# A change to a kernel

A Trainium2 kernel in raw Bass. Each change is traced through the code before it is run; then its result is given, and at the end why.

## The inputs

From the reference program:

~~~python
D_MODEL = 1024
BATCH = 1
SEQ = 1024
DEPTH = 2
DEC_BATCH = 8
DEC_SEQ = 16
PAST_LEN = 256
CHUNK = 64
META = 16
N_HEADS = 16
HEAD_DIM = 64
N_KV_A = 2
WINDOW = 128
WIN_CHUNKS = WINDOW // CHUNK
N_KV_B = 1
N_IDX_HEADS = 8
IDX_DIM = 64
TOPK_MAX = 256
Q_BLOCK = 128
D_FF = 2816
CONV_W = 3
NUM_BUCKETS = 32
MAX_DISTANCE = 128
EPS = 1e-6
N_A = (DEPTH + 1) // 2
N_B = DEPTH // 2
QKV_A = (N_HEADS + 2 * N_KV_A) * HEAD_DIM
QKV_B = (N_HEADS + 2 * N_KV_B) * HEAD_DIM
IN_B = QKV_B + N_IDX_HEADS * IDX_DIM + IDX_DIM + N_IDX_HEADS
SPLIT_B = (N_HEADS * HEAD_DIM, (N_HEADS + N_KV_B) * HEAD_DIM, QKV_B,
           QKV_B + N_IDX_HEADS * IDX_DIM, QKV_B + N_IDX_HEADS * IDX_DIM + IDX_DIM)
kernel_name = "hybrid_swa_sink_dsa_convffn_stream_step"
_drawn_inputs = setup_inputs
def setup_inputs(seed: int = 0) -> dict:
    key = jax.random.key(seed)
    ks = jax.random.split(key, 32)
    f32 = jnp.float32
    nbuf = min(WINDOW, PAST_LEN)
    def nrm(k, shape, scale=1.0):
        return jax.random.normal(k, shape, f32) * scale
    return {
        "x_prompt": nrm(ks[0], (BATCH, SEQ, D_MODEL)),
        "x_sample": nrm(ks[1], (DEC_BATCH, DEC_SEQ, D_MODEL)),
        "cache_meta_k_a": nrm(ks[2], (N_A, DEC_BATCH, META, N_KV_A, HEAD_DIM)),
        "cache_meta_v_a": nrm(ks[3], (N_A, DEC_BATCH, META, N_KV_A, HEAD_DIM)),
        "cache_win_k_a": nrm(ks[4], (N_A, DEC_BATCH, nbuf, N_KV_A, HEAD_DIM)),
        "cache_win_v_a": nrm(ks[5], (N_A, DEC_BATCH, nbuf, N_KV_A, HEAD_DIM)),
        "cache_meta_k_b": nrm(ks[6], (N_B, DEC_BATCH, META, N_KV_B, HEAD_DIM)),
        "cache_meta_v_b": nrm(ks[7], (N_B, DEC_BATCH, META, N_KV_B, HEAD_DIM)),
        "cache_k_b": nrm(ks[8], (N_B, DEC_BATCH, PAST_LEN, N_KV_B, HEAD_DIM)),
        "cache_v_b": nrm(ks[9], (N_B, DEC_BATCH, PAST_LEN, N_KV_B, HEAD_DIM)),
        "cache_kidx_b": nrm(ks[10], (N_B, DEC_BATCH, PAST_LEN, IDX_DIM)),
        "state_conv": nrm(ks[11], (DEPTH, DEC_BATCH, CONV_W - 1, D_FF)),
        "meta_tokens": nrm(ks[12], (META, D_MODEL)),
        "rpe_table": nrm(ks[13], (NUM_BUCKETS, N_HEADS), 0.5),
        "g_attn": 1.0 + nrm(ks[14], (DEPTH, D_MODEL), 0.01),
        "g_ffn": 1.0 + nrm(ks[15], (DEPTH, D_MODEL), 0.01),
        "g_final": 1.0 + nrm(ks[16], (D_MODEL,), 0.01),
        "w_qkv_a": nrm(ks[17], (N_A, D_MODEL, QKV_A), D_MODEL ** -0.5),
        "sinks_a": nrm(ks[18], (N_A, N_HEADS), 0.5),
        "w_o_a": nrm(ks[19], (N_A, N_HEADS * HEAD_DIM, D_MODEL), (N_HEADS * HEAD_DIM) ** -0.5),
        "w_in_b": nrm(ks[20], (N_B, D_MODEL, IN_B), D_MODEL ** -0.5),
        "w_o_b": nrm(ks[21], (N_B, N_HEADS * HEAD_DIM, D_MODEL), (N_HEADS * HEAD_DIM) ** -0.5),
        "w_gate": nrm(ks[22], (DEPTH, D_MODEL, D_FF), D_MODEL ** -0.5),
        "w_up": nrm(ks[23], (DEPTH, D_MODEL, D_FF), D_MODEL ** -0.5),
        "conv_w": nrm(ks[24], (DEPTH, CONV_W, D_FF), CONV_W ** -0.5),
        "conv_b": nrm(ks[25], (DEPTH, D_FF), 0.01),
        "w_down": nrm(ks[26], (DEPTH, D_FF, D_MODEL), D_FF ** -0.5),
    }
def setup_inputs(seed=0):
    import zlib
    import numpy as np
    out = dict(_drawn_inputs(seed))
    spreads = {}
    factors = {'g_attn': 2.943, 'g_ffn': 2.876, 'g_final': 5.714, 'sinks_a': 7.798, 'conv_b': 3.336}
    for name, (base, spread) in spreads.items():
        noise = np.random.default_rng([zlib.crc32(name.encode()), seed]).standard_normal(out[name].shape)
        drawn = base * np.exp(spread * noise) if base else spread * noise
        out[name] = __import__('jax').numpy.asarray(drawn.astype(out[name].dtype))
    for name, factor in factors.items():
        out[name] = (out[name] * factor).astype(out[name].dtype)
    return out
~~~

## The kernel

This version passes the check below. Parts that the changes do not touch are left out, as marked.

~~~python
from contextlib import ExitStack
import numpy as np
import concourse.bass as bass
from concourse import mybir
F32 = mybir.dt.float32
F32R = mybir.dt.float32r
I32 = mybir.dt.int32
I16 = mybir.dt.int16
U16 = mybir.dt.uint16
BF16 = mybir.dt.bfloat16
ALU = mybir.AluOpType
ACT = mybir.ActivationFunctionType
P = 128
D_MODEL = 1024
SEQ = 1024
META = 16
DEC_BATCH = 8
# ... lines 18 to 21 left out
HEADS = 16
HD = 64
# ... lines 24 to 32 left out
BIG = 1e30
# ... lines 34 to 36 left out
MAIN = META + SEQ
# ... lines 38 to 40 left out
QT = SEQ // P
GA = 2 + MAIN + DEC_BATCH * (2 + DEC_SEQ)
BAND = 2 * P
FLEN = 384
SUB = DEC_BATCH * (2 + DEC_SEQ)
CW = META + BAND
# ... lines 47 to 78 left out
def build(nc, a, out):
    with ExitStack() as ctx:
        def sem(name):
            return ctx.enter_context(nc.semaphore(name))
# ... lines 83 to 103 left out
        ident = sb("ident", [P, P])
# ... lines 105 to 112 left out
        sinkn = sb("sink_neg", [P, HEADS])
        small = sb("small", [P, 64])
        rs_f = sb("final_scale", [P, 9])
        kth_c = sb("kth", [P, 4, 7])
        row15 = small[:, 0:HEADS]
# ... lines 118 to 125 stand in the diff
            sc_off[t] = off
            off += META + P * (t + 1)
        SCW = off
        hreg = region(
            FULL,
# ... lines 131 to 164 left out
        XH, XL = x12["xh"], x12["xl"]
        first = XL[:, :, META + 512:META + 512 + 288].bitcast(F32)
# ... lines 167 to 176 left out
        q, OH = x3["q"], x3["oh"]
# ... lines 178 to 201 left out
        tb = [psum(f"ps_tr{i}", [P, 512]) for i in range(2)]
# ... lines 203 to 278 left out
        def cols(t):
            return slice(META + P * t, META + P * (t + 1))
# ... lines 281 to 290 left out
        def plan(units, g0):
            steps, g = [], g0
            for n in range(len(units) + 3):
# ... lines 294 to 300 left out
                if 1 <= n <= len(units):
                    blocks = units[n - 1]["blocks"]
# ... lines 303 to 333 left out
        def units_b():
            us = []
            for b in [-1] + list(range(DEC_BATCH)):
                for p in range(2):
# ... lines 338 to 342 left out
                    else:
                        u["blocks"], u["w"] = [(0, 32), (32, P), (160, P)], 288
# ... lines 345 to 358 left out
        NP = QT * HEADS // 2
        LAG = 2
        def key_tiles(layer, t):
            return list(range(max(t - 1, 0), t + 1)) if layer == 0 else list(range(t + 1))
        def value_groups(layer, base):
            groups, load = [], {"dve": 0.0, "act": 0.0}
# ... lines 365 to 382 stand in the diff
        NV = [0, len(VG[0]), len(VG[0]) + len(VG[1])]
        def of_pair(layer, n):
            return [g for g in VG[layer] if g["n"] == n]
        def groups_to(layer, n):
            return NV[layer] + sum(g["n"] <= n for g in VG[layer])
        def thirds(gs):
            a, b = (len(gs) + 2) // 3, (2 * len(gs) + 2) // 3
            return gs[:a], gs[a:b], gs[b:]
        def finished(layer, j):
            g = VG[layer][j - 2 - NV[layer]] if j - 2 >= NV[layer] else None
            return g["n"] if g and g["last"] else None
        def out_bank(layer, n):
            return po if n % 2 == 0 or (layer and n >= 52) else near
        def pt_slot(layer, j):
            if layer == 0:
                k = j % 6
                return x12["pta"][:, k, :] if k < 3 else x4["pta_v"][:, k - 3, :] if k < 5 else x4["pta_s"][:]
            k = (j - NV[1]) % 7
            return hreg["ptb_a"][:, k, :] if k < 2 else hreg["ptb_b"][:, k - 2, :] if k < 5 else x4["ptb_x"][:, k - 5, :]
        SLOTS = (6, 7)
        def xcol(layer, t, r, i):
            if layer == 0:
                return (1 + 288 * r + P * (i - t + 1)) if t else (129 + 160 * r)
            if r == 0:
                return P * i
            near0 = P * (t + 1) + 2 * META
            if t == 0:
                return near0
            return near0 + P * (i - t + 1) if i >= t - 1 else near0 + BAND + P * i
        def meta_col(layer, t):
            return 257 if layer == 0 else P * (t + 1)
        def x_of(layer, n):
            if layer == 0:
                return x12["xa"][:, n % 3, :]
            return x12["xb"][:, n % 3, :] if n % 3 < 2 else x4["xb2"][:]
# ... lines 418 to 421 left out
        def x_keys(layer, t, r):
            a, b = x_span(layer, t, r)
            return (a, b) if layer else (a + (r == 0), b - (r == 1))
        def stat(k, n, r=None):
            o = 6 * k + 2 * (n % 3)
            return rreg["stats"][:, o:o + 2] if r is None else rreg["stats"][:, o + r:o + r + 1]
# ... lines 428 to 464 left out
        back = [sem(f"residual_back{i}") for i in range(KT)]
# ... lines 466 to 481 left out
        ctx_out = sem("conv_context_stores")
        p_sc = sem("pair_scores_done")
        p_far = sem("pair_far_min_done")
        p_meta = sem("pair_meta_min_done")
# ... lines 486 to 497 stand in the diff
        vbd_in = sem("meta_values_in")
        kbd_done = sem("meta_keys_done")
        mn = sb("row_min", [P, 4])
        rsum = sb("row_sum", [P, 4])
        rinv = sb("row_sum_inv", [P, 4])
# ... lines 503 to 526 left out
        def take_probs(eng, copy, s, units, pt, who, unit0):
            n = s["n"]
            for i, (g, i0, blocks) in enumerate(s["t"]):
# ... lines 530 to 532 left out
                eng.wait_ge(pe_tr, g + 1)
                if n >= 3:
                    eng.wait_ge(s_pv, unit0 + n - 2)
                bank, dst = tb[g % 2], pt(n - 1)
                if blocks[0][1] < P:
                    rows = blocks[0][1]
                    ins = copy(dst[0:rows, i0 * P:(i0 + 1) * P], bank[0:rows, 0:P])
                    if len(blocks) > 1:
                        ins = copy(dst[:, (i0 + 1) * P:(i0 + len(blocks)) * P], bank[:, P:len(blocks) * P])
                else:
                    ins = copy(dst[:, i0 * P:(i0 + len(blocks)) * P], bank[:, 0:len(blocks) * P])
                ins.then_inc(tr_out[g % 2], 1)
# ... lines 545 to 553 left out
        def pre_take_a(eng, copy, g, b, n, is_dve=False):
            if is_dve != (g % 2 == 0):
                return
            eng.wait_ge(pe_tr, g + 1)
            if b >= 2:
                eng.wait_ge(s_scores, 2 * (b - 2) + 4)
            copy(x4["kts_a"][:, b % 2, :], tb[g % 2][:, 0:320]).then_inc(tr_out[g % 2], 1)
        def wait_at(eng, s, value, per, i):
            if i is None:
                eng.wait_ge(s, value)
            else:
                eng.wait_ge(s, value + per * i)
# ... lines 566 to 584 left out
        def ffn_dve(dve, l, j0):
            F0 = l * FT
            ga, gb = x4["ga"], x4["gb"]
            gs = ga[:, 2 + MAIN:GA].rearrange("p (b w) -> p b w", b=DEC_BATCH)
# ... lines 589 to 593 left out
            def gate_take(F, u, j, i):
# ... lines 595 to 602 left out
                dve.tensor_tensor(gs[:, :, 2:], src[:, 2, MAIN - 2 * CH:MAIN - 2 * CH + SAMPLE]
                                  .rearrange("p (b t) -> p b t", b=DEC_BATCH), Rs, ALU.mult).then_inc(evac[j % 2], 1)
            def tap_first(F, u, j, i):
                cc, fs = convc[u], at_f(F, i)
                wait_at(dve, cc_done, 2 * F + 1, 4, i)
                dve.tensor_copy(gs[:, :, 0:2], cc[:, 0:16].rearrange("p (b w) -> p b w", b=DEC_BATCH)).then_inc(cc_done, 1)
# ... lines 609 to 612 left out
                dve.tensor_scalar(x4["ac"][:, 0:GA - 2], ga[:, 0:GA - 2], cc[:, 16:17], cc[:, 19:20],
                                  ALU.mult, ALU.add).then_inc(conv_step, 1)
            def tap_next(F, u, w, i):
                cc, ac = convc[u], x4["ac"][:, 0:GA - 2]
                wait_at(dve, conv_step, 3 * F + w, 6, i)
                dve.scalar_tensor_tensor(ac, ga[:, w:w + GA - 2], cc[:, 16 + w:17 + w], ac, ALU.mult, ALU.add).then_inc(conv_step, 1)
# ... lines 619 to 623 left out
            def up(F, u, j, i):
                wait_at(dve, gul_done, F, 2, i)
                wait_at(dve, mm_done, j + 1, 12, i)
                dve.tensor_tensor(c3(gb[:]), pse(j), c3(R[:]), ALU.mult).then_inc(evac[j % 2], 1)
# ... lines 628 to 633 left out
                dve.tensor_tensor(gv, gv, acs, ALU.mult).then_inc(prod_done, 1)
                wait_at(dve, guh_done, F + 1, 2, i)
                dve.tensor_tensor(x3["gu_lo"][:, u, :], gb[:], x3["gu_hi"][:, u, :].bitcast(F32),
                                  ALU.subtract).then_inc(gul_done, 1)
# ... lines 638 to 658 left out
        def take_ctx(eng, copy, g0, who):
            for gi in range(6):
# ... lines 661 to 664 left out
                eng.wait_ge(pe_tr, g + 1)
                copy(x3["ctx_rows"][:, 4 * gi * P:4 * gi * P + n], tb[g % 2][0:18, 0:n]).then_inc(tr_out[g % 2], 1)
# ... lines 667 to 716 left out
        def pre_take_b(eng, copy, g, b, n, is_dve=False):
            if is_dve != (g % 2 == 0):
                return
            eng.wait_ge(pe_tr, g + 1)
            if b >= 2:
                eng.wait_ge(s_scores, NU_A + 2 * (b - 2) + 4)
            copy(x4["kts_b"][:, b % 2, 0:272], tb[g % 2][:, 0:272]).then_inc(tr_out[g % 2], 1)
        block = ctx.enter_context(nc.Block())
        @block.sync
        def _(sp):
# ... lines 727 to 754 left out
            def store_ctx(l, g0):
                sp.wait_ge(tr_out[0], (g0 + 7) // 2)
                sp.wait_ge(tr_out[1], (g0 + 6) // 2)
                rows = x3["ctx_rows"]
                sp.dma_start(out[11][l, 0], rows[0:2, :]).then_inc(ctx_out, 16)
                sp.dma_start(out[17][l].rearrange("b w f -> (b w) f"), rows[2:18, :]).then_inc(ctx_out, 16)
            sp.dma_start(ident[:], a["c_ident"]).then_inc(ident_in, 16)
# ... lines 762 to 791 left out
            sp.dma_start(bias_dram.rearrange("h p f -> h p f"), x4["brow"][:].unsqueeze(1).to_broadcast([HEADS, P, FLEN])).then_inc(bias_out, 16)
# ... lines 793 to 850 left out
            for b in range(DEC_BATCH):
                r = slice(DEC_SEQ * b, DEC_SEQ * (b + 1))
                sp.dma_start(wk[b, keep:, :], x12["ktok"][r, 1, :]).then_inc(stores, 16)
                sp.dma_start(wv[b, keep:, :], rreg["vsam"][r, :]).then_inc(stores, 16)
# ... lines 855 to 950 left out
                tensor=bias_dram.tensor, offset=127, ap=[[FLEN - 1, P], [S, HEADS], [1, BAND]])).then_inc(bb_in, 16)
            sp.wait_ge(vbd_zero, 2)
            for r in range(2):
                sp.dma_start(rreg["vbd"][16 * r:16 * r + 16, 0, HD * r:HD * (r + 1)], kvtok[0:META, 9, HD:]).then_inc(vbd_in, 16)
            for b in range(3, DEC_BATCH):
                load_stream(b)
            for c in range(C_WOB + 3, C_FFB):
                if c == C_WOB + 5:
                    sp.wait_ge(p_pv, NV[2])
                    for m in range(KT):
                        sp.dma_start(h[:, m, :], park_dram[:, m * T:(m + 1) * T]).then_inc(back[m], 16)
                load_w(c)
            load_ffn(1, C_FFB)
            sp.wait_ge(mm_done, J_FIN - KT)
            gf = a["g_final"]
            sp.dma_start(x12["gfin"][:], bass.AP(tensor=gf.tensor, offset=0, ap=[[0, P], [1, D_MODEL]])).then_inc(gf_in, 16)
# ... lines 967 to 975 left out
        def _(pool):
            def split(c, n=P, waits=None):
# ... lines 978 to 982 left out
                pool.tensor_tensor(wlo[c % 3][:, :, 0:n], raw[c % 2][:, :, 0:n],
                                   whi[c % 3][:, :, 0:n].bitcast(F32), ALU.subtract).then_inc(w_split, 1)
# ... lines 985 to 992 left out
            def split_ffn(c0, m):
# ... lines 994 to 997 left out
                with pool.Fori(0, FT // 2 - 1) as i:
                    for k in range(6):
# ... lines 1000 to 1009 left out
                        pool.tensor_tensor(wlo[c % 3][:], raw[c % 2][:], whi[c % 3][:].bitcast(F32),
                                           ALU.subtract).then_inc(w_split, 1)
                for c in range(c0 + 64, c0 + 66):
                    split(c)
            def stage_rows(b, base, n):
# ... lines 1015 to 1020 left out
                rows = rreg["q_rows"][:, (b + 2) % 2, :]
# ... lines 1022 to 1027 left out
                for p in range(2):
                    i_rows = 2 * (b + 1) + p + (2 * (DEC_BATCH + 1) if base else 0)
                    if i_rows:
                        pool.wait_ge(s_qrows, i_rows)
                    r = slice(64 * p, 64 * p + 64)
                    if base:
                        pool.tensor_copy(rows[r, P * p:P * (p + 1)].rearrange("p (k t) -> p k t", k=KT), q[r, :, c]).then_inc(s_qrows, 1)
# ... lines 1035 to 1047 stand in the diff
                if n >= 3:
                    pool.wait_ge(p_tr, groups_to(0, n - 3))
                c0, step = (0, 545) if t else (128, 289)
                pool.tensor_copy(x12["xa"][:, n % 3, c0:c0 + step + 1:step], sinkn[:, 2 * pr:2 * pr + 2]).then_inc(p_sink, 1)
            def add_masks(n):
                t, pr = divmod(n, 8)
                comb = x12["comb"][:, n % 2, :]
                two = x12["bb"][:, 2 * pr:2 * pr + 2, :]
                if n >= 2:
                    pool.wait_ge(p_min, 2 * (NP + n - 2) + 2)
# ... lines 1058 to 1068 left out
                pool.tensor_tensor(dst, bias, mask.unsqueeze(1).to_broadcast([P, 2, mask.shape[1]]), ALU.add).then_inc(p_comb, 1)
# ... lines 1070 to 1075 left out
            pool.wait_ge(s_srow, 2)
            pool.wait_ge(s_zero, 1)
            for n, u in enumerate(UA):
                if u["kind"] == "stream" and u["g"] == 0:
                    stage_rows(u["b"], 0, n)
# ... lines 1081 to 1091 stand in the diff
                pool.wait_ge(evac[j % 2], j // 2 + 1)
                dst = x4["kt2"][:] if i == 5 else q[:, i - 6, :]
                pool.tensor_tensor(dst, dst, R[:], ALU.mult).then_inc(p_scaled, 1)
            for i, (kind, c0, n) in enumerate(proj_b):
                if i == 1:
# ... lines 1097 to 1104 left out
            pool.wait_ge(s_zero, 2)
            for n in range(NU_B):
                if n % 2 == 0:
                    stage_rows(UB[n]["b"], 1, n)
            pool.wait_ge(s_qrows, 4 * (DEC_BATCH + 1))
# ... lines 1110 to 1120 stand in the diff
        def _(pe):
            def tr_free(g):
                if g >= 2:
                    pe.wait_ge(tr_out[g % 2], g // 2)
            def gemm(c, j, x_hi, x_lo, n=P, gate=None):
# ... lines 1126 to 1129 left out
                for k in range(KT):
                    if gate is not None:
                        pe.wait_ge(xl_done, gate + k + 1)
                    for w, x in ((wh, x_hi), (wh, x_lo), (wl, x_hi)):
                        for m in range(NCH):
                            mm = pe.matmul(ps[j % 2][0:n, m, 0:CH], w[:, k, 0:n], x[:, k, m * CH:(m + 1) * CH],
                                           start=(k == 0 and w is wh and x is x_hi), stop=(k == KT - 1 and w is wl))
# ... lines 1137 to 1196 left out
            def attention(units, steps, scores, values):
                n_units = len(units)
                for s in steps:
# ... lines 1200 to 1205 left out
                    if s["ot"] is not None:
                        pr = units[n - 3]["pairs_before"]
                        tr_free(s["ot"])
                        pe.wait_ge(s_oout, scores["pair0"] + pr + 1)
                        pe.transpose(tb[s["ot"] % 2][:, 0:P], scores["op"][:, pr % 2, :], ident[:]).then_inc(pe_tr, 1)
                    if 2 <= n < n_units + 2:
# ... lines 1212 to 1214 left out
                        if u["first"] and scores["pair0"] + u["pairs_before"] >= 1:
                            pe.wait_ge(s_oout, scores["pair0"] + u["pairs_before"])
                        values(n - 2, u)
                    for g, i0, blocks in s["t"]:
# ... lines 1219 to 1221 left out
                        x = scores["x"](n - 1)
                        for i, (c, rows) in enumerate(blocks):
                            mm = pe.transpose(tb[g % 2][0:rows, i * P:(i + 1) * P], x[:, c:c + rows], ident[:])
                        mm.then_inc(pe_tr, 1)
            def prompt(layer, scores, values, meta_values, n_vbd):
# ... lines 1227 to 1239 stand in the diff
                    m = NP * layer + n
                    pe.wait_ge(p_ev[j % 2], j // 2 + 1)
# ... lines 1242 to 1256 stand in the diff
                    mm.then_inc(p_pv, 1)
                for n in range(NP + LAG):
# ... lines 1259 to 1268 stand in the diff
            pe.wait_ge(gains_in, 48)
            for k in range(KT):
                mm = pe.transpose(tb[0][:, k * 5:(k + 1) * 5], x3["grow"][:, k * P:(k + 1) * P], ident[0:5, 0:5])
            mm.then_inc(pe_tr, 1)
            for g in range(1, G_X):
                tt, kk = divmod(g - 1, 2)
# ... lines 1275 to 1277 left out
                for i in range(4):
                    k = 4 * kk + i
                    if tt < 9:
                        mm = pe.transpose(tb[g % 2][:, i * P:(i + 1) * P], x12["x_in"][:, tt, k * P:(k + 1) * P], ident[:])
                    else:
                        mm = pe.transpose(tb[g % 2][:, i * META:(i + 1) * META], x12["m_in"][:, k * P:(k + 1) * P], ident[0:META, 0:META])
                mm.then_inc(pe_tr, 1)
            def constants():
# ... lines 1286 to 1294 left out
                pe.matmul(tb[g % 2][0:HEADS, 0:FLEN], x3["tab"][:], x3["bsel"][:], start=True, stop=True).then_inc(pe_tr, 1)
# ... lines 1296 to 1315 left out
            pe.transpose(tb[g % 2][:, P:2 * P], x4["vf"][:, MAIN:MAIN + SAMPLE], ident[:]).then_inc(pe_tr, 1)
# ... lines 1317 to 1339 left out
            def pair_scores_a(n):
                t, pr = divmod(n, 8)
# ... lines 1342 to 1344 left out
                nw = BAND if t else P
# ... lines 1346 to 1379 left out
            pe.wait_ge(p_out, NP)
# ... lines 1381 to 1491 left out
            def pair_scores_b(n):
                t, pr = divmod(n, 8)
# ... lines 1494 to 1496 left out
                nw = BAND if t else P
# ... lines 1498 to 1502 left out
                if t < 3:
                    if n >= 2:
                        pe.wait_ge(p_min, 2 * (NP + n - 2) + 2)
                    if F:
                        far_part(0, F)
                else:
                    pe.wait_ge(p_min, 2 * (NP + n - 2) + 2)
# ... lines 1510 to 1514 left out
                    pe.wait_ge(p_min, 2 * (NP + n - 1) + 2)
                    if F > 512:
                        far_part(512, F)
                for r in range(2):
                    o_w = o + META * (r == 1 and t < 7)
                    mm = pe.matmul(far[r][:, o_w:o_w + nw], lhs[r], keys[r][:, META + F:META + F + nw], start=True, stop=True)
                if t < 7:
                    for r, o_m in ((0, o + nw), (1, o)):
# ... lines 1523 to 1529 stand in the diff
            def values_b(n, u):
                pt = x12["pts_b"][:, n % 2, :]
                b = u["b"]
                if b >= 0:
# ... lines 1534 to 1537 left out
                for i, ((_, rows), v) in enumerate(zip(u["blocks"], vs)):
                    mm = pe.matmul(o, pt[0:rows, i * P:(i + 1) * P], v, start=(i == 0), stop=(i == len(vs) - 1))
# ... lines 1540 to 1546 left out
            attention(UB, PLAN_B, {"pre": pre_b, "stream": stream_b, "op": rreg["opa"],
# ... lines 1548 to 1554 left out
            pe.wait_ge(p_out, 2 * NP)
# ... lines 1556 to 1567 left out
            for gi in range(18):
# ... lines 1569 to 1572 left out
                for i in range(4):
                    mm = pe.transpose(tb[g % 2][:, P * i:P * (i + 1)], h[:, 4 * kk + i, c], ident[:])
                mm.then_inc(pe_tr, 1)
        def take_rows(eng, copy, g):
            eng.wait_ge(pe_tr, g + 1)
            bank = tb[g % 2]
            if g == 0:
                src, dst = bank[:, 0:40].rearrange("p (k n) -> p k n", k=KT), gT[:]
            elif g < G_X:
                tt, kk = divmod(g - 1, 2)
                if tt < 9:
                    c = cols(tt) if tt < 8 else slice(MAIN, MAIN + SAMPLE)
                    src, dst = bank[:, :].rearrange("p (k n) -> p k n", k=4), h[:, 4 * kk:4 * kk + 4, c]
                else:
                    src = bank[:, 0:4 * META].rearrange("p (k n) -> p k n", k=4)
                    dst = h[:, 4 * kk:4 * kk + 4, 0:META]
            elif g < G_X + 2:
                src, dst = bank[:, 0:20 * FT].rearrange("p (f n) -> p f n", f=FT), convT[:, g - G_X]
            else:
                src, dst = bank[0:HEADS, 0:FLEN], x4["brow"][:]
            copy(dst, src).then_inc(tr_out[g % 2], 1)
        def take_pair_probs(eng, copy, layer, g):
            j, bank, slot = g["j"], tb[g["j"] % 2], pt_slot(layer, g["j"])
# ... lines 1596 to 1607 stand in the diff
            bank = tb[g % 2]
            if i < 2:
                ins = copy(x12["vtok"][:, 4 * i:4 * i + 4, :], bank[:, :].rearrange("p (k n) -> p k n", k=4))
            elif i == 2:
                copy(x12["vmeta"][:], bank[0:META, 0:P])
                ins = copy(rreg["vsam"][:], bank[:, P:2 * P])
            else:
                copy(x12["ktok"][:, 0:2, :], bank[:, 0:2 * P].rearrange("p (k n) -> p k n", k=2))
                ins = copy(x12["ktok"][0:META, 2, :], bank[0:META, 2 * P:3 * P])
            ins.then_inc(tr_out[g % 2], 1)
        @block.scalar
        def _(act):
            def copy(dst, src, scale=1.0):
                return act.activation(dst, src, ACT.Copy, scale=scale)
            def norm(m, j_prev):
# ... lines 1623 to 1634 left out
                for i in range(NCH if m < 4 else 0):
                    act.wait_ge(ss_done, 3 * m + i + 1)
                    act.activation(R[:, i * CH:(i + 1) * CH], tb[i % 2][:, 0:CH], ACT.Sqrt, bias=eps[:, 0:1]).then_inc(ss_out, 1)
            def attention(units, steps, x_of, w_of, op, out_lo, pt, pt_w, unit0, pair0, pre):
                nu = len(units)
                for s in steps:
# ... lines 1641 to 1643 left out
                    if s["ot"] is not None:
                        g, u = s["ot"], units[n - 3]
                        act.wait_ge(pe_tr, g + 1)
                        bank = tb[g % 2]
                        for p in range(2):
                            dst, src = stream_out(OH, u, p, bank)
                            if src is not None:
                                ins = copy(dst, src)
                        ins.then_inc(s_ohi, 1)
                    if n < nu:
# ... lines 1654 to 1657 left out
                        x = x_of(n)[:, 0:w_of(u)]
                        act.activation(x, x, ACT.Exp, bias=mn[:, n % 4:n % 4 + 1], scale=-1.0,
                                       accum_out=rsum[:, n % 4:n % 4 + 1]).then_inc(s_exp, 1)
                    if 2 <= n < nu + 2 and units[n - 2]["last"]:
                        u = units[n - 2]
                        pr = u["pairs_before"]
                        act.wait_ge(s_pv, unit0 + n - 1)
                        act.wait_ge(s_rinv, unit0 + n - 1)
                        i = (n - 2) % 4
                        copy(op[:, pr % 2, :].rearrange("p (a d) -> p a d", a=2),
# ... lines 1668 to 1683 stand in the diff
                    if layer == 0 and r == 0:
                        act.wait_ge(p_sink, n + 1)
                    a, b = x_span(layer, n // 8, r)
                    x = x_of(layer, n)[:, a:b]
                    act.activation(x, x, ACT.Exp, bias=stat(0, n, r), scale=-1.0, accum_out=stat(1, n, r)).then_inc(p_exp, 1)
                for n in range(NP + LAG):
                    parts = thirds(of_pair(layer, n - LAG)) if n >= LAG else ([], [], [])
                    part(parts[0])
                    if n < NP:
                        probs(n, 0)
                    part(parts[1])
# ... lines 1695 to 1702 stand in the diff
            act.wait_ge(tr_out[1], G_X // 2)
            act.wait_ge(dve_setup, 3)
            norm(0, 0)
            for g in range(G_X, G_LOAD):
                take_rows(act, copy, g)
# ... lines 1708 to 1711 left out
            attention(UA, PLAN_A, lambda n: x12["xs_a"][:, n % 3, :], lambda u: u["w"] + 1, rreg["opa"], XL,
# ... lines 1713 to 1728 left out
            def take_cached(b):
# ... lines 1730 to 1733 left out
                copy(x3["kit_s"][:, b % 2, :], tb[g % 2][:, 0:PAST]).then_inc(tr_out[g % 2], 1)
# ... lines 1735 to 1755 left out
            def take_kv_b(g):
# ... lines 1757 to 1759 left out
                copy(hreg["kvtok"][:, k:k + m, :], tb[g % 2][:, 0:P * m].rearrange("p (k n) -> p k n", k=m)).then_inc(tr_out[g % 2], 1)
# ... lines 1761 to 1781 left out
        def _(dve):
            def copy(dst, src):
                return dve.tensor_copy(dst, src)
            def low_part(m, k):
                dve.wait_ge(xh_done, 8 * m + k + 1)
                g = gT[:, k, NORM_G[m]:NORM_G[m] + 1]
                dve.scalar_tensor_tensor(XL[:, k, :], h[:, k, :], g, XH[:, k, :].bitcast(F32),
                                         ALU.mult, ALU.subtract).then_inc(xl_done, 1)
# ... lines 1790 to 1816 left out
            def attention(units, steps, reduce_unit, out_lo, pt, unit0, pair0, pre, between=None):
                nu = len(units)
                for s in steps:
# ... lines 1820 to 1827 left out
                    if 1 <= n <= nu:
                        i = (n - 1) % 4
                        dve.wait_ge(s_exp, unit0 + n)
                        if n >= 5:
                            dve.wait_ge(s_oout, pair0 + units[n - 5]["pairs_before"] + (1 if units[n - 5]["last"] else 0))
                        dve.reciprocal(rinv[:, i:i + 1], rsum[:, i:i + 1]).then_inc(s_rinv, 1)
                    if s["ot"] is not None:
                        g, u = s["ot"], units[n - 3]
                        dve.wait_ge(s_ohi, pair0 + u["pairs_before"] + 1)
                        bank = tb[g % 2]
                        for p in range(2):
                            dst, src = stream_out(out_lo, u, p, bank)
                            hi, _ = stream_out(OH, u, p, bank)
                            if src is not None:
                                ins = dve.tensor_tensor(dst, src, hi.bitcast(F32), ALU.subtract)
                        ins.then_inc(tr_out[g % 2], 1)
                    take_probs(dve, copy, s, units, pt, "dve", unit0)
                    if between is not None:
# ... lines 1846 to 1855 stand in the diff
                            take_pair_probs(dve, copy, layer, g)
                        if finished(layer, g["j"]) is not None:
                            finish(finished(layer, g["j"]))
                for n in range(NP + LAG):
                    parts = thirds(of_pair(layer, n - LAG)) if n >= LAG else ([], [], [])
                    if n < NP:
                        if n >= 3:
                            dve.wait_ge(p_tr, groups_to(layer, n - 3))
# ... lines 1864 to 1867 left out
                    part(parts[0])
                    if 1 <= n <= NP:
                        dve.wait_ge(p_exp, 2 * (NP * layer + n))
                        dve.reciprocal(stat(2, n - 1), stat(1, n - 1)).then_inc(p_rinv, 1)
                    if n < NP and layer == 1:
                        reduce_near(n, 0)
                    part(parts[1])
                    if n < NP:
# ... lines 1876 to 1891 left out
            dve.tensor_tensor(sinkn[:], row15, sinkn[:], ALU.subtract).then_inc(s_srow, 1)
            dve.tensor_tensor(srow[:, :, 2], srow[:, :, 1], srow[:, :, 0], ALU.subtract).then_inc(s_srow, 1)
            for i, (kind, c0, _) in enumerate(proj_a):
# ... lines 1895 to 1897 left out
                if kind == "k":
                    dve.tensor_tensor(c3(x4["kt0"][0:64, :]), src[0:64], c3(R[0:64, :]), ALU.mult)
                    ins = dve.tensor_tensor(c3(x4["kt1"][64:128, :]), src[64:128], c3(R[64:128, :]), ALU.mult)
                elif kind == "v":
                    ins = dve.tensor_tensor(c3(x4["vf"][:]), src, c3(R[:]), ALU.mult)
                else:
                    ins = dve.scalar_tensor_tensor(c3(q[:, c0 // P, :]), src, -HD ** -0.5, c3(R[:]), ALU.mult, ALU.mult)
                ins.then_inc(evac[j % 2], 1)
# ... lines 1906 to 1912 left out
            dve.memset(rreg["vbd"][:], 0.0).then_inc(vbd_zero, 1)
            dve.memset(rreg["q_rows"][:], 0.0).then_inc(s_zero, 1)
            ca = x12["ca"]
            dve.memset(x4["sbias_a"][:, :, 0:META], 0.0).then_inc(ca_done, 1)
            dve.memset(OH[:, :, T - 2:T].bitcast(F32), 0.0).then_inc(pad_done, 1)
            dve.wait_ge(ca_done, 1)
            dve.wait_ge(sb_in, 16 * 32)
            def mask_window():
                dve.wait_ge(ca_in, 80)
                dve.memset(ca[:, :, BAND:BAND + 2 * META], 0.0).then_inc(ca_done, 1)
                dve.memset(first[0:64, :, 64:P], BIG).then_inc(ca_done, 1)
                dve.memset(first[0:64, :, CW - P + META + 64:288], BIG).then_inc(ca_done, 1)
# ... lines 1925 to 1935 left out
            def reduce_pair_a(n, r):
                t, pr = divmod(n, 8)
# ... lines 1938 to 1943 left out
                dve.tensor_tensor_reduce(x_of(0, n)[:, a:b], far[r][:, o:o + w], bias, 1.0,
                                         sinkn[:, 2 * pr + r:2 * pr + r + 1], ALU.add, ALU.min, stat(0, n, r)).then_inc(p_min, 1)
# ... lines 1946 to 1953 left out
            dve.tensor_tensor(c3(x4["kit"][0:72, :]), pse(J_PB)[0:72], c3(R[0:72, :]), ALU.mult).then_inc(evac[J_PB % 2], 1)
            dve.wait_ge(parked, 16)
            dve.wait_ge(ctx_out, 32)
            def take_qi(i):
# ... lines 1958 to 1965 left out
                dve.tensor_tensor(c3(dst[:]), pse(j), c3(R[:]), ALU.mult).then_inc(evac[j % 2], 1)
# ... lines 1967 to 1970 left out
            for par in range(2):
# ... lines 1972 to 1976 left out
                dve.tensor_scalar(kitok[:, 5 * par:5 * par + n, HD:], src[:, :, HD:], wi_scale, None, ALU.mult).then_inc(tr_out[g % 2], 1)
            dve.memset(x4["kit"][64:128, :], 0.0).then_inc(ki_zero, 1)
            take_qi(1)
            def add_scores(n):
# ... lines 1981 to 1985 left out
                if hd == 0:
                    dve.tensor_scalar(dst, src, w, None, ALU.mult).then_inc(ix_acc, 1)
                else:
                    dve.wait_ge(ix_acc, n - 5)
                    dve.scalar_tensor_tensor(dst, src, w, dst, ALU.mult, ALU.add).then_inc(ix_acc, 1)
# ... lines 1991 to 1999 left out
            for b in range(DEC_BATCH):
# ... lines 2001 to 2003 left out
                dve.tensor_scalar(x, x, x3["wi_rows"][:, b:b + 1], None, ALU.mult).then_inc(ix_acc, 1)
# ... lines 2005 to 2011 left out
            def done(ins):
                ins.then_inc(srch, 1)
# ... lines 2014 to 2030 left out
            for c in range(6):
                ins = dve.memset(inadm[c], -BIG)
# ... lines 2033 to 2045 left out
            def flip(fill):
                for c in range(7):
                    x = search_cols(c)
                    ins = dve.tensor_scalar(x, x, sign[:, c:c + 1], None, ALU.mult)
                done(ins)
                for c in range(6):
                    ins = dve.memset(inadm[c], fill)
                done(ins)
            def bits(view, kind, top, rounds, unroll):
                for k in range(unroll + 1):
                    ins = dve.memset(bv[:, k:k + 1], 2.0 ** (top - k))
# ... lines 2057 to 2059 left out
                with dve.Fori(0, rounds) as i:
                    for j in range(unroll):
                        wait_at(dve, cand_new, CAND[kind] + j, unroll, i)
                        dve.tensor_scalar(above, candm, bv[:, j + 1:j + 2], None, ALU.subtract).then_inc(srch, 1)
# ... lines 2064 to 2066 left out
                        dve.scalar_tensor_tensor(candm, pred, bv[:, j:j + 1], above, ALU.mult, ALU.add).then_inc(cand_new, 1)
                    wait_at(dve, cand_new, CAND[kind] + unroll, unroll, i)
                    dve.tensor_scalar(bv, bv, 2.0 ** -unroll, None, ALU.mult).then_inc(srch, 1)
# ... lines 2070 to 2076 left out
            for c in range(7):
                ins = dve.scalar_tensor_tensor(low_kept(c), high_half(c), high[:, c:c + 1], low_half(c), ALU.is_equal, ALU.mult)
# ... lines 2079 to 2093 left out
            def mask_step(c, k, start):
# ... lines 2095 to 2099 left out
                if k == 0:
                    dve.tensor_scalar(x, x, sign[:, c:c + 1], None, ALU.mult).then_inc(srch, 1)
# ... lines 2102 to 2108 left out
                elif k == 3:
                    dve.tensor_scalar(A, x, t1, None, ALU.is_equal)
                    dve.tensor_tensor(n1, K_[:, c:c + 1], cnt[:, c:c + 1], ALU.subtract).then_inc(srch, 1)
                elif k == 4:
                    dve.tensor_tensor_scan(B, A, A, 0.0, ALU.add, ALU.bypass).then_inc(srch, 1)
                elif k == 5:
                    dve.scalar_tensor_tensor(A, B, n1, A, ALU.is_le, ALU.mult).then_inc(srch, 1)
                elif k == 6:
                    dve.scalar_tensor_tensor(A, x, t1, A, ALU.is_gt, ALU.add).then_inc(srch, 1)
                elif k == 7:
                    dve.tensor_scalar(x, A, -BIG, BIG, ALU.mult, ALU.add).then_inc(srch, 1)
# ... lines 2120 to 2130 left out
            dve.memset(rreg["vbd"][:], 0.0).then_inc(vbd_zero, 1)
            dve.memset(rreg["kbd"][:], 0.0).then_inc(kbd_done, 1)
            dve.memset(rreg["q_rows"][:], 0.0).then_inc(s_zero, 1)
# ... lines 2134 to 2136 left out
                dve.tensor_copy(rreg["kbd"][HD * r:HD * (r + 1), META * r:META * (r + 1)],
                                x4["kt2"][HD * r:HD * (r + 1), 0:META]).then_inc(kbd_done, 1)
            dve.memset(OH[:, :, T - 2:T].bitcast(F32), 0.0).then_inc(pad_done, 1)
# ... lines 2140 to 2148 left out
            def reduce_far_b(n, r):
# ... lines 2150 to 2158 left out
                dve.tensor_tensor_reduce(x_of(1, n)[:, x0:x0 + F], far[r][:, f0:f0 + F], mask_b(t)[:, META:META + F],
                                         1.0, BIG, ALU.add, ALU.min, stat(3, n, r)).then_inc(p_far, 1)
            def reduce_near_b(n, r):
# ... lines 2162 to 2170 left out
                c0, nw = (CW * r, CW) if t else (P + 144 * r, 144)
                x0 = far_keys(t) if r == 0 else w
                if t == 7:
                    x_m, x_w = (x0 + BAND, x0) if r == 0 else (x0, x0 + META)
                    c_m, c_w = (c0 + BAND, c0) if r == 0 else (c0, c0 + META)
                    dve.tensor_tensor_reduce(x[:, x_m:x_m + META], near[:, META * r:META * (r + 1)], comb[:, c_m:c_m + META],
                                             1.0, init, ALU.add, ALU.min, stat(3, n, r)).then_inc(p_meta, 1)
                    dve.wait_ge(p_meta, 2 * (n - 56) + r + 1)
                    x0, c0, nw = x_w, c_w, BAND
                dve.tensor_tensor_reduce(x[:, x0:x0 + nw], far[r][:, o:o + nw], comb[:, c0:c0 + nw],
                                         1.0, init, ALU.add, ALU.min, stat(0, n, r)).then_inc(p_min, 1)
# ... lines 2182 to 2195 left out
            for gi in range(18):
# ... lines 2197 to 2199 left out
                dve.scalar_tensor_tensor(x12["yt"][:, tt, 512 * kk:512 * (kk + 1)], tb[g % 2][:], rs_f[:, tt:tt + 1],
                                         x12["gfin"][:, 512 * kk:512 * (kk + 1)], ALU.mult, ALU.mult).then_inc(tr_out[g % 2], 1)
# ... lines 2202 to 2225 left out
~~~

## The check

Each version is built for the chip and then run in the instruction-level simulator with its race detector on. The run must end, and the outputs must be finite and agree with the reference within bounds. A version can fail by a data race, a semaphore race, a deadlock, NaN or inf, wrong values, a read of memory that it has not written, or a refusal by the build. The simulator fills memory that was never written with NaN and refuses most reads of bytes that still belong to an earlier tile.

## Change 1, to the kernel above

~~~diff
--- before.py
+++ after.py
@@ -118,8 +118,8 @@
         FULL = KT * T * 4
         rreg = region(4 * T + 56, [("rms_scale", [P, T], F32)],
                       [("q_rows", [P, 2, 2 * P], F32), ("opa", [P, 2, P], F32),
-                       ("vsam", [P, P], F32), ("vbd", [32, 2, P], F32), ("stats", [P, 24], F32)],
-                      [("skip_rows", [P, 2, 2 * P], F32), ("skip_opa", [P, 2, P], F32), ("kbd", [P, 32], F32)])
+                       ("vsam", [P, P], F32), ("vbd", [P, 2, P], F32), ("stats", [P, 24], F32)],
+                      [("skip_rows", [P, 2, 2 * P], F32), ("o_scaled", [P, 2, P], F32), ("kbd", [P, 32], F32)])
         R = rreg["rms_scale"]
         sc_off, off = {}, 0
         for t in range(2, QT):
@@ -365,18 +365,16 @@
             for n in range(NP):
                 t = n // 8
                 w = (272 if t else 144) if layer == 0 else width_b(t)
-                load["dve"] += 2 * (w + 230) + 450 + (layer and t >= 2) * 460 + (layer and t < 4) * 500
-                load["act"] += 2 * (0.85 * w + 470) + 275
-                blocks = [(r, i) for i in key_tiles(layer, t) for r in range(2)] + ["meta"]
+                load["dve"] += 2 * (w + 300) + 450 + (layer and t >= 2) * 460
+                load["act"] += 2 * (0.85 * w + 470)
+                blocks = [(r, i) for i in key_tiles(layer, t) for r in range(2)] + ["meta", "rinv"]
                 for b0 in range(0, len(blocks), 4):
                     part = blocks[b0:b0 + 4]
-                    nw = sum(b != "meta" for b in part)
-                    cost = {"dve": (170 + 135 * nw) * (nw > 0) + 260 * ("meta" in part),
-                            "act": (180 + 106 * nw) * (nw > 0) + 280 * ("meta" in part)}
+                    cost = {"dve": 165 + 132 * len(part), "act": 180 + 105 * len(part)}
                     who = min(cost, key=lambda e: load[e] + cost[e])
                     load[who] += cost[who]
                     groups.append({"n": n, "t": t, "blocks": part, "who": who, "j": base + len(groups),
-                                   "first": b0 == 0, "last": "meta" in part})
+                                   "first": b0 == 0, "last": "rinv" in part})
             return groups
         VG = [value_groups(0, 0)]
         VG.append(value_groups(1, len(VG[0])))
@@ -486,12 +484,12 @@
         p_min = sem("pair_row_min_done")
         p_exp = sem("pair_probs_done")
         p_rinv = sem("pair_row_sum_inverse_done")
-        p_norm = sem("pair_probs_scaled")
         p_tr = sem("pair_probs_transposed")
         p_ev = [sem("pair_probs_out0"), sem("pair_probs_out1")]
         p_pv = sem("pair_values_done")
         p_ohi = sem("pair_output_hi_done")
         p_out = sem("pair_output_lo_done")
+        p_mul = sem("pair_output_scaled")
         p_sink = sem("pair_sinks_set")
         p_comb = sem("pair_bias_plus_mask_done")
         vbd_zero = sem("meta_values_zeroed")
@@ -1035,13 +1033,14 @@
                     else:
                         pool.tensor_copy(rows.rearrange("p (g a k t) -> p g a k t", g=KV_A, a=2, t=DEC_SEQ)[r, :, p],
                                                q[r, :, c].rearrange("p (g k) t -> p g k t", g=KV_A)).then_inc(s_qrows, 1)
-            def norm_pair(layer, n):
-                t, m = n // 8, NP * layer + n
-                pool.wait_ge(p_rinv, m + 1)
-                for r in range(2):
-                    a, b = x_keys(layer, t, r)
-                    x = x_of(layer, n)[:, a:b]
-                    pool.tensor_scalar(x, x, stat(2, n, r), None, ALU.mult).then_inc(p_norm, 1)
+            def split_output(layer, n):
+                t, pr = divmod(n, 8)
+                m = NP * layer + n
+                o = rreg["o_scaled"][:, n % 2, :]
+                pool.wait_ge(p_mul, m + 1)
+                pool.tensor_copy(OH[:, pr, cols(t)], o).then_inc(p_ohi, 1)
+                pool.wait_ge(p_ohi, m + 1)
+                pool.tensor_tensor(XL[:, pr, cols(t)], o, OH[:, pr, cols(t)].bitcast(F32), ALU.subtract).then_inc(p_out, 1)
             def set_sinks(n):
                 t, pr = divmod(n, 8)
                 pool.wait_ge(p_sc, 1)
@@ -1081,11 +1080,11 @@
                     pool.wait_ge(s_qrows, 2 * (u["b"] + 2))
                 pool.wait_ge(pe_tr, UA[n - 3]["t_end"]) if n >= 3 else pool.wait_ge(mm_done, J_WOA)
                 pool.tensor_copy(x12["xs_a"][:, n % 3, 0:1], srow[:, u["g"], 2:3]).then_inc(s_sink, 1)
-            for n in range(NP + 1):
+            for n in range(NP + LAG + 1):
                 if n < NP:
                     set_sinks(n)
-                if n >= 1:
-                    norm_pair(0, n - 1)
+                if n >= LAG + 1:
+                    split_output(0, n - LAG - 1)
             split_ffn(C_FFA, 1)
             def scale_rows(i):
                 j = J_PB + i
@@ -1110,11 +1109,11 @@
             pool.wait_ge(bb_in, 16)
             pool.wait_ge(masks, 8)
             add_masks(0)
-            for n in range(NP + 1):
+            for n in range(NP + LAG + 1):
                 if n + 1 < NP:
                     add_masks(n + 1)
-                if n >= 1:
-                    norm_pair(1, n - 1)
+                if n >= LAG + 1:
+                    split_output(1, n - LAG - 1)
             split_ffn(C_FFB, 3)
             add_squares(4)
         @block.tensor
@@ -1227,13 +1226,18 @@
                 def transposes(g):
                     j, n, t = g["j"], g["n"], g["t"]
                     if g["first"]:
-                        pe.wait_ge(p_norm, 2 * (NP * layer + n) + 2)
+                        pe.wait_ge(p_exp, 2 * (NP * layer + n) + 2)
                     if j >= 2:
                         pe.wait_ge(p_ev[j % 2], j // 2)
                     x = x_of(layer, n)
                     for i, b in enumerate(g["blocks"]):
-                        c, rows = (meta_col(layer, t), 2 * META) if b == "meta" else (xcol(layer, t, *b), P)
-                        mm = pe.transpose(tb[j % 2][0:rows, P * i:P * (i + 1)], x[:, c:c + rows], ident[:])
+                        if b == "rinv":
+                            pe.wait_ge(p_rinv, NP * layer + n + 1)
+                            src = stat(2, n).unsqueeze(2).to_broadcast([P, 2, HD])
+                        else:
+                            c = meta_col(layer, t) if b == "meta" else xcol(layer, t, *b)
+                            src = x[:, c:c + P]
+                        mm = pe.transpose(tb[j % 2][:, P * i:P * (i + 1)], src, ident[:])
                     mm.then_inc(p_tr, 1)
                 def products(g):
                     j, n = g["j"], g["n"]
@@ -1242,15 +1246,15 @@
                     if g["first"]:
                         single = layer and n >= 52
                         if m >= 2 or single:
-                            pe.wait_ge(p_out, m if single else m - 1)
+                            pe.wait_ge(p_mul, m if single else m - 1)
                     bank, slot, tiles = out_bank(layer, n), pt_slot(layer, j), key_tiles(layer, g["t"])
                     for i, b in enumerate(g["blocks"]):
                         p = slot[:, P * i:P * (i + 1)]
                         if b == "meta":
                             if n == 0:
                                 pe.wait_ge(vbd_in, n_vbd)
-                            mm = pe.matmul(bank[:, 0:P], meta_values(n % 8), p[0:2 * META, :], start=False, stop=True)
-                        else:
+                            mm = pe.matmul(bank[:, 0:P], meta_values(n % 8), p, start=False, stop=True)
+                        elif b != "rinv":
                             r, tile = b
                             mm = pe.matmul(bank[HD * r:HD * (r + 1), 0:P], values(n % 8, tile), p,
                                            start=(tile == tiles[0]), stop=False)
@@ -1259,10 +1263,13 @@
                     if n < NP:
                         scores(n)
                     if n >= LAG:
-                        for g in of_pair(layer, n - LAG):
-                            transposes(g)
-                            if g["j"] - 2 >= NV[layer]:
-                                products(VG[layer][g["j"] - 2 - NV[layer]])
+                        gs = of_pair(layer, n - LAG)
+                        for i in range(0, len(gs), 2):
+                            for g in gs[i:i + 2]:
+                                transposes(g)
+                            for g in gs[i:i + 2]:
+                                if g["j"] - 2 >= NV[layer]:
+                                    products(VG[layer][g["j"] - 2 - NV[layer]])
                 for g in VG[layer][-2:]:
                     products(g)
             pe.wait_ge(ident_in, 16)
@@ -1523,7 +1530,7 @@
                         mm = pe.matmul(far[r][:, o_m:o_m + META], lhs[r], keys[r][:, 0:META], start=True, stop=True)
                 else:
                     if n == 56:
-                        pe.wait_ge(p_out, NP + 52)
+                        pe.wait_ge(p_mul, NP + 52)
                         pe.wait_ge(kbd_done, 3)
                     mm = pe.matmul(near[:, 0:2 * META], q[:, pr, cols(t)], rreg["kbd"][:], start=True, stop=True)
                 mm.then_inc(p_sc, 1)
@@ -1596,12 +1603,11 @@
             eng.wait_ge(p_tr, j + 1)
             if j - SLOTS[layer] >= NV[layer]:
                 eng.wait_ge(p_pv, j - SLOTS[layer] + 1)
-            nw = sum(b != "meta" for b in g["blocks"])
-            if nw:
-                ins = copy(slot[:, 0:P * nw], bank[:, 0:P * nw])
-            if g["last"]:
-                ins = copy(slot[0:2 * META, P * nw:P * (nw + 1)], bank[0:2 * META, P * nw:P * (nw + 1)])
-            ins.then_inc(p_ev[j % 2], 1)
+            old = VG[layer][j - SLOTS[layer] - NV[layer]] if j - SLOTS[layer] >= NV[layer] else None
+            if old and old["last"]:
+                eng.wait_ge(p_mul, NP * layer + old["n"] + 1)
+            w = P * len(g["blocks"])
+            copy(slot[:, 0:w], bank[:, 0:w]).then_inc(p_ev[j % 2], 1)
         def take_kv_a(eng, copy, g):
             eng.wait_ge(pe_tr, g + 1)
             i = g - G_KV_A
@@ -1668,16 +1674,10 @@
                              po[:, 0:HD].unsqueeze(1).to_broadcast([P, 2, HD]), rinv[:, i:i + 1]).then_inc(s_oout, 1)
                     take_probs(act, copy, s, units, pt, "act", unit0)
             def prompt(layer):
-                def finish(n):
-                    t, pr = divmod(n, 8)
-                    act.wait_ge(p_pv, groups_to(layer, n))
-                    copy(OH[:, pr, cols(t)], out_bank(layer, n)[:, 0:P]).then_inc(p_ohi, 1)
                 def part(gs):
                     for g in gs:
                         if g["who"] == "act":
                             take_pair_probs(act, copy, layer, g)
-                        if finished(layer, g["j"]) is not None:
-                            finish(finished(layer, g["j"]))
                 def probs(n, r):
                     m = NP * layer + n
                     act.wait_ge(p_min, 2 * m + r + 1)
@@ -1695,8 +1695,6 @@
                     if n < NP:
                         probs(n, 1)
                     part(parts[2])
-                for n in sorted({g["n"] for g in VG[layer][-2:] if g["last"]}):
-                    finish(n)
             for g in range(1, G_X, 2):
                 take_rows(act, copy, g)
             act.wait_ge(tr_out[0], (G_X + 1) // 2)
@@ -1846,10 +1844,14 @@
                         between(n)
             def prompt(layer, reduce_far, reduce_near, between=None):
                 def finish(n):
-                    t, pr = divmod(n, 8)
-                    dve.wait_ge(p_ohi, NP * layer + n + 1)
-                    dve.tensor_tensor(XL[:, pr, cols(t)], out_bank(layer, n)[:, 0:P],
-                                      OH[:, pr, cols(t)].bitcast(F32), ALU.subtract).then_inc(p_out, 1)
+                    m = NP * layer + n
+                    g = of_pair(layer, n)[-1]
+                    i = len(g["blocks"]) - 1
+                    dve.wait_ge(p_pv, g["j"] + 1)
+                    if m >= 2:
+                        dve.wait_ge(p_out, m - 1)
+                    dve.tensor_tensor(rreg["o_scaled"][:, n % 2, :], out_bank(layer, n)[:, 0:P],
+                                      pt_slot(layer, g["j"])[:, P * i:P * (i + 1)], ALU.mult).then_inc(p_mul, 1)
                 def part(gs):
                     for g in gs:
                         if g["who"] == "dve":
~~~

### Trace

1. Hunks in order.
 - Regions: `vbd` goes from 32 to 128 partitions; `skip_opa` becomes `o_scaled` [P,2,P].
 - `value_groups`: a block "rinv" follows "meta" in each pair, and costs change.
 - Semaphores: `p_norm` goes, `p_mul` comes.
 - Pool: `norm_pair` goes; `split_output` writes `OH` and `XL`, with loops up to `NP + LAG + 1`.
 - PE transposes: wait on `p_exp`, 128-column meta block, broadcast of `stat(2, n)`.
 - PE products: wait on `p_mul`, meta with K = 128, transposes and products in chunks of two.
 - Scores at n = 56: wait on `p_mul`.
 - `take_pair_probs`: one copy, plus a `p_mul` wait on slot reuse.
 - ACT: `finish` and its tail go. DVE: `finish` multiplies bank by slot into `o_scaled`.

2. Region bytes. `q_rows` 2048, `opa` 1024, `vsam` 512, `vbd` 1024 and `stats` 96 give 4704 per partition. The per-partition size of `vbd` was already 1024, so no offset moves. `o_scaled` lies at 2048..3071, exactly over `opa`. Could the first `finish` hit a decode read of `opa`? DVE's decode attention takes each output transpose after `s_ohi`, which follows `pe_tr`, so the reads are done. Closed.

3. Rows 32..127 of `vbd`. `dve.memset(rreg["vbd"][:], 0.0)` names the whole tensor, so it now zeroes 128 partitions. SP waits `vbd_zero, 2` before the layer 1 loads, and PE waits `vbd_in`. The layer 0 SP wait is left out. The new rows overlay `R`; the neighbouring `q_rows` memset already covered all partitions of `R`, and the waits in front are left out.

4. Meta columns. Layer 0, t = 0: 257..384, with the last sink at 417. Layer 0, t ≥ 1: 257..384 of 546. Layer 1, t = 0: 128..255, inside 288. The extra 96 columns are exponentials of head r = 1: finite, at most 1 and multiplied by zero rows. No NaN enters.

5. The "rinv" block. `stat(2, n)` broadcast to [P, 2, 64] transposes to rows 0..63 for head 0 and 64..127 for head 1, the same layout as `bank[HD * r:HD * (r + 1)]`. The scaling is per query and per head, as needed. The sink is in the sum through the exp's `accum_out`. Whether the builder takes a three-dimensional input to `pe.transpose` is not shown; the Trainium skill does not say. The slot dtype is not printed either.

6. Reuse of `stat(2, ·)`. Pair n+3 writes it at DVE trip n+4. DVE trip n+3 already waited `p_tr >= groups_to(layer, n)`. The last case is trip 64 overwriting pair 60: trip 63 waited `groups_to(60)`. Closed.

7. Group counts. Blocks per pair are 2·tiles + 2. Layer 0: 4 at t = 0 and 6 later, so 1 or 2 groups. Layer 1: 4, 6, 8, 10, 12, 14, 16, 18, so 1, 2, 2, 3, 3, 4, 4, 5 groups. Counts are even, so "meta" and "rinv" share a group and `mm` exists for `p_pv`.

8. Deadlock in layer 0 at t = 0? Pool trip k runs `set_sinks(k)`, then `split_output(k-3)`. The matching `finish(k-3)` comes at DVE trip k+1, in part 0, before that trip's `p_exp` wait. It needs products of k-3, issued after transposes of k-1, which need exp(k-1) and reciprocal(k-1). All of these are earlier. At t ≥ 1, `finish(k-3)` is at DVE trip k, part 1, needing exp(k-1). No cycle. Layer 1: `add_masks(k)` comes after `split_output(k-5)`, whose multiply is at DVE trip k-1 at latest. No cycle.

9. Chunked PE order with one bank, n ≥ 52. Let L be the last group of n-1. PE runs transposes L+1, L+2; products up to L; later products(L+1), waiting `p_mul` for n-1. DVE issues `finish(n-1)` after group L+2, whose transpose is already out. At t = 7 groups L+1 and L+2 are both in part 0. Closes. Scores at 56 wait `p_mul, NP + 52`, covering pair 51, the last one in `near`.

10. `o_scaled` slots. `finish(m)` waits `p_out, m - 1`, so `split_output(m-2)` has ended. `split_output` waits `p_ohi` before reading `OH` back, which orders the two Pool instructions. `p_mul`, `p_ohi` and `p_out` each have one incrementing engine. `p_ev` has two, but transposes(j) require group j-2 taken, so the counts are unambiguous.

11. Probability slots now have a second reader. Before, a slot was last read by a PE matmul, so `p_pv` meant it was free. Now `finish` waits `p_pv` for group j and only then reads `pt_slot(layer, g["j"])`. Inside the loop `take_pair_probs` covers this with `eng.wait_ge(p_mul, NP * layer + old["n"] + 1)`. Does anything else reuse slot memory on `p_pv` alone? SP does:
 `sp.wait_ge(p_pv, NV[2])`, then `sp.dma_start(h[:, m, :], park_dram[...])` for every m.

12. Which slot does `finish(63)` of layer 1 read? Layer 1 has 8·(1+2+2+3+3+4+4+5) = 192 groups. The last index is 191, and 191 % 7 = 2. `pt_slot` then returns `hreg["ptb_b"][:, 0, :]`. Its group is [meta, rinv], so i = 1 and columns 128..255 are read. `hreg` is a region of `FULL` = `KT * T * 4` bytes, the size of `h`, and `h` is parked and brought back. The line naming `h` in the region is left out, but that size, the parking and this very wait fit only the overlay. The eight DMAs fill the whole of it, so any offset is hit.

13. Could another wait order SP behind `p_mul`? SP before the restore does `load_w(C_WOB + 3)` and `load_w(C_WOB + 4)`. `raw` has two buffers and `whi`/`wlo` three, so these need chunks C_WOB+1 and +2 split, which three split slots permit before the prompt. Only C_WOB+5 needs the split of +3, which waits for a gemm after `p_out`; the restore is placed just before it. The bodies of `load_w` and the early splits are left out, yet nothing printed puts SP behind `p_mul`. The DVE read and the SP writes are both released by the same count `p_pv = NV[2]`.

14. Pair 62 is safe: products of 63 wait `p_mul` for it. Only the last pair is exposed. The Trainium skill's overview says the engines run in parallel and synchronise only through semaphores, so the race stands however soon the DVE read usually runs.

15. Weighing. The loop protocol, bank reuse, stats and sinks close. Open but unshown are the builder's view of the broadcast transpose and the early weight splits. The one printed fault is the unordered DVE read of `ptb_b` slot 0 in `finish(63)` against the restore of `h` in layer 1. It does not depend on the schedule, as no semaphore joins the two. The forecast is a data race.

Verdict before the run: it fails with a data race (chance of passing: 12 in 100).

### Result

The version was refused by the build.

~~~text
AssertionError: matmul: the stationary operand (lhsT) lowers to [[24, 128], [1, 2], [0, 64]], which must be a [K, M] pattern with exactly one free dimension (got 3 dims including the partition dim); slice or rearrange lhsT so its free dims merge (the compiler back end: "RHS AP can only have one free dimension")
  line 1119, in build: @block.tensor
  line 1384, in _: prompt(0, pair_scores_a, lambda pr, tile: x12["vtok"][:, tile, HD * (pr // 4):HD * (pr // 4 + 1)],
  line 1269, in prompt: transposes(g)
  line 1240, in transposes: mm = pe.transpose(tb[j % 2][:, P * i:P * (i + 1)], src, ident[:])
~~~

## Trying a fix

The build stops at layer 0's first "rinv" block. Step 5 left this operand open. `stat(2, n).unsqueeze(2).to_broadcast([P, 2, HD])` has partition pair [24, 128], the row of `stats` over 128 partitions, then [1, 2] for the heads and [0, 64] for the repeats. Steps 1 and 0 cannot merge, and `pe.transpose` passes its input as stationary operand, which may have one free dimension. The change brought in that source. A repair needs the same layout from single-dimension operands: one transpose per head, `stat(2, n, r)` repeated 64 times, into partitions 64r to 64r + 63. This keeps the block without a new buffer. The other printed transposes use plain slices. Steps 11 to 13 add a separate hazard: SP restores `h` on `p_pv` alone while `finish(63)` may still read `ptb_b`; a `p_mul` wait supplies that order.

~~~diff
--- before.py
+++ after.py
@@ -956,4 +956,5 @@
                 if c == C_WOB + 5:
                     sp.wait_ge(p_pv, NV[2])
+                    sp.wait_ge(p_mul, 2 * NP)
                     for m in range(KT):
                         sp.dma_start(h[:, m, :], park_dram[:, m * T:(m + 1) * T]).then_inc(back[m], 16)
@@ -1234,9 +1235,10 @@
                         if b == "rinv":
                             pe.wait_ge(p_rinv, NP * layer + n + 1)
-                            src = stat(2, n).unsqueeze(2).to_broadcast([P, 2, HD])
+                            for r in range(2):
+                                mm = pe.transpose(tb[j % 2][HD * r:HD * (r + 1), P * i:P * (i + 1)],
+                                                  stat(2, n, r).to_broadcast([P, HD]), ident[:])
                         else:
                             c = meta_col(layer, t) if b == "meta" else xcol(layer, t, *b)
-                            src = x[:, c:c + P]
-                        mm = pe.transpose(tb[j % 2][:, P * i:P * (i + 1)], src, ident[:])
+                            mm = pe.transpose(tb[j % 2][:, P * i:P * (i + 1)], x[:, c:c + P], ident[:])
                     mm.then_inc(p_tr, 1)
                 def products(g):
~~~

Each head's input now has one free dimension of step 0 and count 64, and both transposes precede the group's single `p_tr` increment, so no count changes. The SP wait for 2 * NP = 128 multiplies orders the last slot read before the restore, and `finish(63)` needs nothing from it. Risks are the builder's view of the step-0 operand, the unprinted slot dtype in the multiply, and left-out reuse of `pta_s` or `vbd` memory. A pass is somewhat likelier than not. Chance of passing: 57 in 100.

The patched version was refused by the build.

~~~text
DOES NOT COMPILE: (Matmult: I-3640)Source Kernel "kernel:"File "kernel.py",line 1238 [INTERNAL_ERROR] [NCC_IBIR151] PSUM partition on transpose matrix multiplication outputs must be 0, got partition 64 instead!
[cut]
~~~

### A second try, on top of the first

The first fault is gone: the build no longer objects to the operand's free dimensions. The first patch fell short, because it moved the second head's transpose to a destination that transpose mode may not use. With `HD` = 64 the slice `tb[j % 2][HD * r:HD * (r + 1), ...]` starts at partition 0 for r = 0 and at 64 for r = 1; the message's 64 is that second start, and it demands 0. The repair must still put head 1's inverses in rows 64 to 127. An ordinary `pe.matmul` computes `lhsT.T @ rhs`, so repeated inverses times `ident` give the same block, and `products` already writes matmuls into `bank[HD * r:HD * (r + 1), 0:P]`. Both operands keep one free dimension. The other printed transposes start at partition 0. The `p_mul` wait on SP stays.

~~~diff
--- before.py
+++ after.py
@@ -1236,6 +1236,6 @@
                             pe.wait_ge(p_rinv, NP * layer + n + 1)
                             for r in range(2):
-                                mm = pe.transpose(tb[j % 2][HD * r:HD * (r + 1), P * i:P * (i + 1)],
-                                                  stat(2, n, r).to_broadcast([P, HD]), ident[:])
+                                mm = pe.matmul(tb[j % 2][HD * r:HD * (r + 1), P * i:P * (i + 1)],
+                                               stat(2, n, r).to_broadcast([P, HD]), ident[:], start=True, stop=True)
                         else:
                             c = meta_col(layer, t) if b == "meta" else xcol(layer, t, *b)
~~~

The matmul form may start at partition 64, and multiplying by `ident` copies each inverse into 64 rows. `start=True` clears written-bits of the bank's quadrants, but the group's earlier blocks are complete and nothing accumulates in `tb`, so their data stay. The two writes touch different partitions, and `p_tr` still rises once. Left are the step-0 stationary operand, the unprinted slot dtype read in `finish`, and simulator faults that two refusals may have hidden. A pass is slightly more likely than not. Chance of passing: 60 in 100.

The patched version passed the check.

The run confirms that both refusals are gone and that the outputs agree with the reference; the patched version was not run on a chip. The patch cures the fault and keeps the change: one broadcast transpose becomes two matmuls per pair. The SP wait on `p_mul` was never tested alone, and the overlay of `h` with `ptb_b` rests on a left-out line. The `p_pv` wait kept beside it is now redundant. The second try's remark that nothing accumulates in `tb` is shown only for the printed lines of `prompt`: the matmuls behind `ss_done`, whose sums the norm reads from `tb`, are left out.

## Why change 1 failed

One rule decides the case, from the build's message: a stationary operand has exactly one free dimension. A second rule, that a transpose writes from partition 0 of PSUM, stopped only the first try; the change itself kept to it. Steps 1 and 0 do not merge: the outer step is 1, not 64 × 0 = 0.

Before the change, `transposes` took only plain column slices and wrote from row 0. The reciprocal never reached PE: Pool's `norm_pair` applied `stat(2, n, r)` as a per-partition scalar.

On a chip. The build refuses this version, so no program exists and nothing reaches a chip.

The trace in hindsight. Step 5 stopped short. It verified the row layout of the broadcast, noted that "Whether the builder takes a three-dimensional input to `pe.transpose` is not shown", and went on without writing out the pattern. The printed [P, 24] shape, `stat` and the broadcast were enough to show that the free dimensions do not merge. Step 15 then ranked a race above it, though a refusal by the build comes before any race can be observed. It called the race "The one printed fault", which is false, since the operand that the build refused is printed too, and so it forecast the wrong kind of failure.

The race of steps 11 to 13 rests on printed lines for its order: SP waits on `p_pv` while DVE's last `finish` still reads a probability slot. Its overlay with `h` is inferred, and no run shows the race. The patched version does not have it, since SP now waits for `p_mul` to reach `2 * NP` as well.

To carry over. When a change feeds a new view, broadcast or not, to `pe.transpose` or to the stationary side of a matmul, write out its [step, count] pairs and check that the free dimensions merge into one. A [1, 2] pair followed by [0, 64] does not. Check also that every float32 transpose, as all here are, writes from PSUM partition 0, in particular where a cure splits one.
